# A change to a kernel

A Trainium2 kernel in raw Bass. Each change is traced through the code before it is run; then its result is given, and at the end why.

## The inputs

From the reference program:

~~~python
D_MODEL = 1024
BATCH = 1
SEQ = 256
DEPTH = 2
N_HEADS_A = 8
HEAD_DIM_A = 64
D_A = N_HEADS_A * HEAD_DIM_A
ATTN_PATTERNS = ((128, 1), (512, 4), (2048, 16))
ATTN_BLOCK = 128
NUM_BUCKETS = 32
MAX_DISTANCE = 2048
N_HEADS_M = 4
HEAD_DIM_M = 128
D_M = N_HEADS_M * HEAD_DIM_M
CONV_K = 4
MLSTM_CHUNK = 128
P_IN = 3 * D_A + 2 * D_M
D_FF = 2816
N_EXPERTS = 8
TOP_K = 2
D_FF_E = 3584
N_DENSE = (DEPTH + 1) // 2
N_MOE = DEPTH // 2
ALPHA = (2.0 * DEPTH) ** 0.25
BETA = (8.0 * DEPTH) ** -0.25
LN_EPS = 1e-5
CONV_CH = D_MODEL // 4
CONV_WIDTH = 31
MOBA_HEADS = 4
MOBA_HEAD_DIM = D_MODEL // 16
MOBA_WIDTH = MOBA_HEADS * MOBA_HEAD_DIM
MOBA_BLOCK = 256
MOBA_TOPK = 3
MOBA_Q_CHUNK = 64
GLA_HEADS = 4
GLA_WIDTH = D_MODEL // 2
GLA_DV = GLA_WIDTH // GLA_HEADS
GLA_DK = GLA_DV // 2
GLA_GATE_RANK = 16
GLA_TAU = 16.0
GLA_CHUNK = 32
MIX_WIDTH = CONV_CH + MOBA_WIDTH + GLA_WIDTH
FFN_CONV_WIDTH = 3
NORM_EPS = 1e-6
NEG_INF = -1e30
COL_A = 2 * CONV_CH
COL_B = 3 * MOBA_WIDTH
def setup_inputs(seed=0):
    out = dict(first_inputs(seed))
    for name, value in second_inputs(seed + 1).items():
        if name != "x":
            out[name + "_2"] = value
    return out
def setup_inputs(seed=0):
    import zlib
    import numpy as np
    out = dict(_drawn_inputs(seed))
    spreads = {}
    factors = {'b_gate': 8.0,
     'conv_b': 2.947,
     'm_norm_g': 6.485,
     'router_b': 7.921,
     'conv_b_2': 2.705,
     'conv_ln_b_2': 6.216,
     'gla_gate_b_2': 2.734,
     'ffn_conv_b_2': 3.057}
    for name, (base, spread) in spreads.items():
        noise = np.random.default_rng([zlib.crc32(name.encode()), seed]).standard_normal(out[name].shape)
        drawn = base * np.exp(spread * noise) if base else spread * noise
        out[name] = __import__('jax').numpy.asarray(drawn.astype(out[name].dtype))
    for name, factor in factors.items():
        out[name] = (out[name] * factor).astype(out[name].dtype)
    return out
~~~

## The kernel

This version passes the check below. Parts that the changes do not touch are left out, as marked.

~~~python
from contextlib import ExitStack
import numpy as np
import concourse.bass as bass
from concourse import mybir
ALU = mybir.AluOpType
ACT = mybir.ActivationFunctionType
F32 = mybir.dt.float32
F32R = mybir.dt.float32r
BF16 = mybir.dt.bfloat16
I32 = mybir.dt.int32
AX_X = mybir.AxisListType.X
P = 128
TT = 2
S = TT * P
D = 1024
KC = D // P
HALF = 512
NEG = -1e30
ALPHA = 4.0 ** 0.25
# ... lines 20 to 23 left out
HM, HDM = 4, 128
# ... lines 25 to 28 left out
E_N, D_FF_E = 8, 3584
# ... lines 30 to 33 left out
GCH = 32
# ... lines 35 to 44 left out
MOE_STEPS = D_FF_E // HALF
# ... lines 46 to 50 left out
MOE_UNIT0 = LAYER1_UNITS + MIX1_UNITS
# ... lines 52 to 62 stand in the diff
MERGE_UNITS = tuple((kind, c) for kind, n in (("ga", 4), ("gm", 4), ("a", 2), ("m", 2)) for c in range(n))
# ... lines 64 to 75 left out
OUT2_ROWS = (2, 3, 1, 0)
# ... lines 77 to 83 stand in the diff
BUCKET_W = 384
def constants():
    parts = {}
    def put(name, value):
        parts[name] = np.ascontiguousarray(np.broadcast_to(value, (P, np.shape(value)[-1] if np.ndim(value) else P)),
                                           dtype=np.float32)
# ... lines 90 to 100 left out
    put("causal", np.where(dist >= 0, 0.0, NEG))
    put("glamask", (p // GCH == j // GCH) & (p <= j))
# ... lines 103 to 108 stand in the diff
    exact = BUCKETS // 2
    log_b = exact + (np.log(np.maximum(u, exact).astype(np.float32) / exact) / np.log(2048 / exact)
# ... lines 111 to 116 left out
class Count:
    def __init__(self, const, terms=()):
        self.const, self.terms = const, tuple(terms)
    def __add__(self, n):
        if isinstance(n, Count):
            return Count(self.const + n.const, self.terms + n.terms)
        return Count(self.const + n, self.terms)
    def __mul__(self, n):
        return Count(self.const * n, [(r, k * n) for r, k in self.terms])
    def loop(self, register, step):
        if isinstance(register, int):
            return Count(self.const + register * step, self.terms)
        return Count(self.const, self.terms + ((register, step),))
    def value(self, scale=1, plus=0):
        out = self.const * scale + plus
        for register, k in self.terms:
            out = register * (k * scale) + out
        return out
    def turns(self, ring):
        assert all(k % ring == 0 for _, k in self.terms)
        return Count(self.const // ring, [(r, k // ring) for r, k in self.terms])
# ... lines 138 to 145 left out
def spread(ap, axis, n):
    ap = ap.unsqueeze(axis)
    shape = list(ap.shape)
    shape[axis] = n
    return ap.to_broadcast(shape)
def build(nc, A, out):
    ctx = ExitStack()
    with ctx:
# ... lines 154 to 160 stand in the diff
        w_lo = sb("w_lo", [P, SPL, UW], F32R)
        x = sb("x", [P, TT, D])
# ... lines 163 to 174 left out
        stat = sb("stat", [P, 256])
# ... lines 176 to 181 left out
        K = {}
        def const_tile(name, group, scope=None):
# ... lines 184 to 190 left out
        ident, ones = K["ident"], K["ones"]
        with ExitStack() as b1:
# ... lines 193 to 240 left out
            with ExitStack() as s:
# ... lines 242 to 244 left out
                hT_lo = sb("hT_lo", [P, 2, 2, S], F32R, scope=s)
# ... lines 246 to 263 stand in the diff
            with ExitStack() as s:
# ... lines 265 to 306 left out
        ps = ctx.enter_context(nc.psum_tensor("ps", [P, 8, HALF], F32))
# ... lines 308 to 312 left out
        def bank(b, *shape):
            n = int(np.prod(shape))
            v = ps[:, b:b + -(-n // HALF), :].rearrange("p b n -> p (b n)")[:, 0:n]
            if len(shape) == 2:
                v = v.rearrange("p (a b) -> p a b", a=shape[0])
            if len(shape) == 3:
                v = v.rearrange("p (a b c) -> p a b c", a=shape[0], b=shape[1])
            return v
# ... lines 321 to 323 left out
        def _(sp):
            def load(u, src, width):
                slot = u.const % RAW
                sp.wait_ge(S_.lo_ready, u.value(plus=1))
                dst = raw[:, slot, 0:width].rearrange("p (k n) -> p k n", k=src.shape[1])
                sp.dma_start(dst, src).then_inc(raw_landed[slot], 16)
            def columns(w, c0, n):
                return w.rearrange("(k p) n -> p k n", p=P)[:, :, c0:c0 + n]
            def feed_forward(u, w13, w2, steps):
# ... lines 333 to 341 left out
                pairs = (steps - 1) // 2
# ... lines 343 to 359 left out
            def expert_step(item, e, before, j):
                _, at = moe_step(item, j)
                for i in range(2):
                    load(at + i, expert_up(e, j, 0, i), UW)
                for i in range(2):
# ... lines 365 to 370 stand in the diff
                    for j in range(EARLY, MOE_STEPS):
                        expert_step(item, e, e, j)
# ... lines 373 to 378 stand in the diff
            sp.dma_start(onehot_sb[:], A["onehot"]).then_inc(S_.table_loaded, 16)
            sp.dma_start(relrow[:], A["rel_bias"]).then_inc(S_.table_loaded, 16)
            sp.dma_start(x[:], A["x"][0].rearrange("(t p) d -> p t d", p=P)).then_inc(S_.x_loaded, 16)
            for L in range(2):
                u = Count(0).loop(L, LAYER1_UNITS)
                w_in, w_gate = A["w_in"][L], A["w_gate"][L]
                for n, c in enumerate(IN1_COLS):
# ... lines 386 to 392 left out
                    if (L, n) == (0, 3):
                        sp.dma_start(cst_init[:], A["const3"]).then_inc(S_.start_loaded, 16)
                        sp.dma_start(cst1[:], A["const1"]).then_inc(S_.start_loaded, 16)
# ... lines 396 to 411 left out
            sp.wait_ge(S_.extra_ready, 1)
            extra = sp.value_load(extra_sb[0:1, 0:1], min_val=0, max_val=1)
            with sp.If(extra == 1):
# ... lines 415 to 420 stand in the diff
            for i in range(2):
                load(block2_units(extra) + (i - 2), expert_down(E_N - 1, MOE_STEPS - 1, i), UW)
# ... lines 423 to 430 left out
            for h in range(2):
                sp.wait_ge(S_.result_ready, h + 1)
                sp.dma_start(out[0].rearrange("(t p) d -> p t d", p=P)[:, :, h * HALF:(h + 1) * HALF],
                             xn[:, :, h * HALF:(h + 1) * HALF]).then_inc(S_.result_stored, 16)
            sp.wait_ge(S_.result_stored, 32)
        @block.gpsimd
        def _(pool):
# ... lines 438 to 443 left out
            pool.dma_start(bias_rows.rearrange("(h n) -> h n", h=HA), bvec[:]).then_inc(S_.rows_stored, 16)
            pool.wait_ge(S_.rows_stored, 16)
            for L in range(2):
# ... lines 447 to 464 left out
                    pool.wait_ge(S_.conv1_done, 1)
# ... lines 466 to 471 stand in the diff
                    for l in range(2):
# ... lines 473 to 475 left out
                if L:
                    pool.dma_start(x_rows.rearrange("(t p) d -> p t d", p=P), x[:]).then_inc(S_.rows_stored, 16)
                pool.dma_start(norm_gb[:, 0, :], over(A["ln_g"][L, 1], D)).then_inc(S_.norm_loaded, 16)
                pool.dma_start(norm_gb[:, 1, :], over(A["ln_b"][L, 1], D)).then_inc(S_.norm_loaded, 16)
# ... lines 480 to 483 left out
            extra = pool.value_load(extra_sb[0:1, 0:1], min_val=0, max_val=1)
# ... lines 485 to 492 stand in the diff
                pool.wait_ge(S_.xn_ready, L * 4 + 12)
# ... lines 494 to 521 left out
            pool.dma_start(norm_gb[:, 0, :], over(A["final_g_2"], D)).then_inc(S_.norm2_loaded, 16)
        @block.tensor
        def _(pe):
# ... lines 525 to 589 left out
            def feed_forward(u, steps, count, hh, hl, sig, xT):
# ... lines 591 to 615 left out
                pairs = (steps - 1) // 2
# ... lines 617 to 659 left out
            def mixer1(L, u):
# ... lines 661 to 703 left out
                def scores(tile, h, b, col):
                    rows = slice(64 * (h % 2), 64 * (h % 2) + 64)
# ... lines 706 to 843 left out
            def router():
                for k in range(KC):
                    if k % 2 == 0:
                        pe.wait_ge(S_.xT_lo_ready, 12 + (9 + k // 2))
# ... lines 848 to 859 stand in the diff
                for t in range(TT):
                    m = pe.matmul(ps[:, 7, 0:8], ones, chosen[:, t], start=t == 0, stop=t == TT - 1)
                m.then_inc(S_.slots_psum, 1)
            def experts():
# ... lines 864 to 871 left out
                def token_sums(item):
                    pe.wait_ge(S_.pick_ready, item.value(plus=1))
                    for t in range(TT):
                        m = pe.matmul(ps[:, 0, 0:1], pick[:, t, :], K["token"][:, t:t + 1], start=t == 0, stop=t == TT - 1)
                    m.then_inc(S_.token_psum, 1)
# ... lines 877 to 882 left out
                def up(at, b, tokens=None):
                    for i in range(2):
                        w = unit_parts(at + i, 4, HALF)
                        if tokens is not None:
                            pe.wait_ge(S_.xg_lo_ready, tokens.value(2, 1 + i))
# ... lines 888 to 896 left out
                def down_half(w, i, h, first, last, buf=0):
                    hT = [v[:, buf].rearrange("p c n -> p (c n)") for v in (hT_hi, hT_lo)]
                    for c in range(2):
                        m = product(ps[:, 4 + h, :], [v[:, (2 * i + c) * P:(2 * i + c + 1) * P] for v in hT],
                                    [v[:, c, h * HALF:(h + 1) * HALF] for v in w], first and (i, c) == (0, 0), last and (i, c) == (1, 1))
                    return m
# ... lines 903 to 911 left out
                def last_down(at, n):
                    pe.wait_ge(S_.heT_lo_ready, n.value(plus=1))
                    w = [unit_parts(at, 2, D)]
# ... lines 915 to 921 stand in the diff
                    pe.wait_ge(S_.silue_ready, n.value(plus=1))
                    up(at, 6, item if j == 0 else None)
                    hidden_T(n + -1)
                    up(at + 2, 2)
# ... lines 926 to 987 stand in the diff
# ... lines 988 to 1014 left out
                def within_chunks():
                    pe.wait_ge(S_.qkg_ready, L + 1)
# ... lines 1017 to 1029 stand in the diff
                    for n in range(NCH - 1):
                        rows = slice(GCH * (n % 4), GCH * (n % 4) + GCH)
                        for c in range(2):
                            for half in range(2):
# ... lines 1034 to 1040 stand in the diff
                        rows = slice(64 * (h % 2), 64 * (h % 2) + 64)
                        m = pe.matmul(ps[:, banks[h % 2], (h // 2) * n:(h // 2) * n + n], qbT[rows, h // 2, tile * P:(tile + 1) * P],
                                      kbT[rows, h // 2, 0:n], start=True, stop=True)
                    m.then_inc(S_.scores2, 1)
                def gla_out(heads):
                    for h in heads:
                        rows = slice(64 * (h % 2), 64 * (h % 2) + 64)
# ... lines 1048 to 1146 left out
            extra = pe.value_load(extra_sb[0:1, 0:1], min_val=0, max_val=1)
# ... lines 1148 to 1152 left out
        def _(act):
# ... lines 1154 to 1158 left out
            def used(u):
                act.wait_ge(S_.unit_used, u.value(plus=SPL + 1))
# ... lines 1161 to 1199 left out
            def feed_forward(u, steps, count, hh, sig, gated, lead):
                def step(j, at, odd, dyn, first=False, led=False):
                    if not first:
                        if not led:
                            split(at + 1)
                        split(at + 2)
                    gated(at, odd, dyn, [at + (2 if first else 3)] + ([at + 3] if first and lead else []))
                    act.wait_ge(sig["h_ready"], dyn.value(plus=3))
                    act.activation(hh[:, odd], sig["h"][:, odd].rearrange("p (c n) -> p c n", c=2), ACT.Copy)\
                       .then_inc(sig["h_hi_ready"], 1)
                step(0, u, 0, count, True)
                pairs = (steps - 1) // 2
# ... lines 1212 to 1235 left out
            def mixer1(L, u):
# ... lines 1237 to 1291 left out
                act.activation(stat[:, 24:32], ps[:, 2, 8:16], ACT.Exp, scale=-1.0).then_inc(S_.am_ready, 1)
# ... lines 1293 to 1309 left out
                def pT_pair(pair):
                    for h in (2 * pair, 2 * pair + 1):
# ... lines 1312 to 1314 left out
                        act.activation(pT1[:, h % 2], bank(3 + h % 2, 3, P), ACT.Copy).then_inc(S_.pT1_ready, 1)
# ... lines 1316 to 1345 left out
                for b in range(4):
                    act.wait_ge(S_.merged_ready, L * 4 + b + 1)
                    act.activation(xT_hi[:, 2 * b:2 * b + 2, :], ga[:, 2 * b:2 * b + 2, :], ACT.Copy).then_inc(S_.xT_hi_ready, 1)
# ... lines 1349 to 1354 left out
                x_parts(L * 8 + 4, 0, beta(2 * L))
# ... lines 1356 to 1364 stand in the diff
                        act.wait_ge(S_.xg_psum, item.value(2, b + 1))
                        act.activation(xg_hi[:, 4 * b:4 * b + 4, :], bank(b, 4, P), ACT.Copy).then_inc(S_.xg_hi_ready, 1)
# ... lines 1367 to 1369 left out
                def hidden_part(n, buf=0):
                    act.wait_ge(S_.heT_psum, n.value(plus=1))
# ... lines 1372 to 1378 stand in the diff
                    split(at + 2)
                    if j == 1 and follows:
                        expert_out(at + -1)
                    split(at + 3)
                    split(at + 4)
# ... lines 1384 to 1398 stand in the diff
                split(Count(MOE_UNIT0 + 4))
                for j in range(1, EARLY):
                    step(Count(0), j, False)
                act.wait_ge(S_.extra_ready, 1)
                extra = act.value_load(extra_sb[0:1, 0:1], min_val=0, max_val=1)
# ... lines 1404 to 1410 left out
                for j in range(EARLY, MOE_STEPS):
                    step(item, j, leads=False)
                n, at = moe_step(item + 1, 0)
                hidden_part(n + -1, 1)
                split(at + 1)
# ... lines 1416 to 1425 stand in the diff
                x_parts(L * 8 + 16, 4, scale=gain(2 * L))
# ... lines 1427 to 1438 left out
                act.activation(cols2[:], ps[:, 7, 0:252], ACT.Copy).then_inc(S_.p2_cols_ready, 1)
                act.wait_ge(S_.g16_psum, L + 1)
                act.activation(gT[:], ps[0:16, 6, 0:S], ACT.Copy).then_inc(S_.g16_ready, 1)
# ... lines 1442 to 1459 left out
                act.activation(cumT[:], cumT[:], ACT.Exp, scale=1.0 / TAU).then_inc(S_.gexp_ready, 1)
# ... lines 1461 to 1467 stand in the diff
                m.then_inc(S_.kd_ready, 1)
# ... lines 1469 to 1482 left out
                def pT_pair(pair):
                    for h in (2 * pair, 2 * pair + 1):
# ... lines 1485 to 1487 left out
                        act.activation(pT2[:, h % 2], bank(2 + h % 2, 3, P), ACT.Copy).then_inc(S_.pT2_ready, 1)
# ... lines 1489 to 1512 left out
                act.activation(yA_hi[:, 0:2, :], cvT[:], ACT.Copy).then_inc(S_.yT2_hi_ready, 1)
# ... lines 1514 to 1518 left out
            act.activation(stat[:, 0:1], ones[:, 0:1], ACT.Copy).then_inc(S_.hi_ready, RAW)
            act.wait_ge(S_.bvec_psum, 1)
            act.activation(bvec[:], ps[0:HA, 0, 0:BUCKET_W], ACT.Copy).then_inc(S_.bvec_ready, 1)
# ... lines 1522 to 1530 left out
            extra = act.value_load(extra_sb[0:1, 0:1], min_val=0, max_val=1)
# ... lines 1532 to 1540 left out
        def _(dve):
# ... lines 1542 to 1545 left out
            def used(u):
                dve.wait_ge(S_.unit_used, u.value(plus=SPL + 1))
# ... lines 1548 to 1575 left out
            def col(a, n=1):
                return stat[:, a:a + n]
# ... lines 1578 to 1648 left out
            def feed_forward(u, steps, count, hh, hl, sig, hidden, lead):
                def step(at, odd, dyn, first=False, led=False):
                    if not first:
                        if not led:
                            split(at + 1)
                        split(at + 2)
                    hidden(at, odd, dyn, [at + (2 if first else 3)] + ([at + 3] if first and lead else []))
                    dve.wait_ge(sig["h_hi_ready"], dyn.value(plus=1))
                    dve.tensor_tensor(hl[:, odd], sig["h"][:, odd].rearrange("p (c n) -> p c n", c=2),
                                      hh[:, odd].bitcast(F32), ALU.subtract).then_inc(sig["h_lo_ready"], 1)
                step(u, 0, count, True)
                pairs = (steps - 1) // 2
# ... lines 1661 to 1687 left out
            def mixer1(L, u):
# ... lines 1689 to 1748 left out
                dve.scalar_tensor_tensor(wt0[:, :, 0:P], mu[:, :, 0:P], -1.0, spread(K["future"], 1, HM), ALU.mult, ALU.add)
                dve.scalar_tensor_tensor(wt1[:], mu[:, :, P:S], -1.0, spread(K["future"], 1, HM), ALU.mult, ALU.add)\
# ... lines 1751 to 1776 left out
                pairs = [(t, h) for t in range(TT) for h in range(HM)]
# ... lines 1778 to 1816 left out
                for m_, (kind, c) in enumerate(MERGE_UNITS):
# ... lines 1818 to 1834 left out
                    if kind == "m":
                        for half in range(2):
# ... lines 1837 to 1844 left out
                            dve.tensor_tensor(ga[:, q, :], ga[:, q, :], gm[:, q, :], ALU.add).then_inc(S_.merged_ready, 1)
# ... lines 1846 to 1867 left out
            def router():
# ... lines 1869 to 1872 left out
                pairs = [cmp2[:, i].rearrange("p t (e j) -> p t e j", e=E_N) for i in range(2)]
                dve.tensor_tensor(pairs[0], other, own, ALU.is_gt)
                dve.tensor_tensor(pairs[1], other, own, ALU.is_equal)
# ... lines 1876 to 1888 stand in the diff
                dve.tensor_tensor(rt[:, 3], rt[:, 1], bank(5, TT, E_N), ALU.mult)
# ... lines 1890 to 1893 left out
                    m = dve.tensor_scalar(pick[:, t, :], K["iota"], slot_of[:, t, 0:1], None, ALU.is_equal)
# ... lines 1895 to 1898 left out
                dve.tensor_scalar(extra_sb[:], stat[0:1, 102:103], float(P), 1.0, ALU.is_gt, ALU.mult).then_inc(S_.extra_ready, 1)
                dve.tensor_scalar(slot_of[:, :, E_N:2 * E_N], slot_of[:, :, 0:E_N], float(P), None, ALU.subtract)
                dve.memset(slot_of[:, :, 2 * E_N:], -1.0)
                dve.memset(gate_of[:, :, 2 * E_N:], 0.0)
# ... lines 1903 to 1909 stand in the diff
                dve.drain()
                dve.reciprocal(col(100, 2), col(100, 2))
                dve.drain()
                dve.tensor_tensor(rt[:, 0], rt[:, 0], spread(col(100, 2), 2, E_N), ALU.mult)
# ... lines 1914 to 1921 stand in the diff
                    for t in range(TT):
                        m = dve.tensor_scalar(pick[:, t, :], K["iota"], slot_of[:, t, bass.ds(at, 1)], None, ALU.is_equal)
                    m.then_inc(S_.pick_ready, 1)
                def tokens(item):
                    for b in range(2):
                        dve.wait_ge(S_.xg_hi_ready, item.value(2, b + 1))
                        dve.tensor_tensor(xg_lo[:, 4 * b:4 * b + 4, :], bank(b, 4, P), xg_hi[:, 4 * b:4 * b + 4, :].bitcast(F32),
                                          ALU.subtract).then_inc(S_.xg_lo_ready, 1)
# ... lines 1930 to 1932 left out
                def hidden_part(n, buf=0):
# ... lines 1934 to 1948 stand in the diff
                        split(at + 1)
                    if j == MOE_STEPS - 1 and leads:
# ... lines 1951 to 1974 stand in the diff
                    split(Count(MOE_UNIT0 + n))
                dve.wait_ge(S_.silue_ready, 2)
# ... lines 1977 to 1982 stand in the diff
                    for j in range(EARLY, MOE_STEPS):
                        step(item, j)
# ... lines 1985 to 1987 left out
                for j in range(EARLY, MOE_STEPS):
                    step(item, j, leads=False)
                n, at = moe_step(item + 1, 0)
                hidden_part(n + -1, 1)
# ... lines 1992 to 2002 stand in the diff
                    half_stats(t, h)
            def mixer2(L, u):
# ... lines 2005 to 2047 left out
                dve.tensor_tensor(w16_lo[:], w16[:], w16_hi[:].bitcast(F32), ALU.subtract).then_inc(S_.w16_split, 1)
# ... lines 2049 to 2080 left out
                dve.drain()
# ... lines 2082 to 2088 stand in the diff
                ahead(5)
# ... lines 2090 to 2096 stand in the diff
                        if n == 0:
                            m = dve.tensor_copy(st8[:, 1, c, :], step)
# ... lines 2099 to 2123 left out
                dve.scalar_tensor_tensor(col(96, 8), var, RMS_EPS, col(104, 8), ALU.add, ALU.add).then_inc(S_.sqrt2_in, 1)
# ... lines 2125 to 2143 left out
                dve.tensor_tensor(cvT[:], cvT[:], conv_part[:], ALU.add).then_inc(S_.conv_ready, 1)
# ... lines 2145 to 2152 left out
                dve.tensor_scalar(col(112, 8), col(112, 8), RMS_EPS, None, ALU.add).then_inc(S_.sqrt2_in, 1)
# ... lines 2154 to 2170 left out
                dve.tensor_scalar(agT[:, 0, :], ps[:, 7, S:2 * S], 1.0 / S, LN_EPS, ALU.mult, ALU.add).then_inc(S_.sqrt2_in, 1)
# ... lines 2172 to 2234 left out
            extra = dve.value_load(extra_sb[0:1, 0:1], min_val=0, max_val=1)
# ... lines 2236 to 2261 left out
    A = {name: nc.dram_tensor(f"in_{name}", a.shape, mybir.dt.from_np(a.dtype), kind="ExternalInput").ap()
         for name, a in arrays.items()}
# ... lines 2264 to 2267 left out
~~~

## The check

Each version is built for the chip and then run in the instruction-level simulator with its race detector on. The run must end, and the outputs must be finite and agree with the reference within bounds. A version can fail by a data race, a semaphore race, a deadlock, NaN or inf, wrong values, a read of memory that it has not written, or a refusal by the build. The simulator fills memory that was never written with NaN and refuses most reads of bytes that still belong to an earlier tile. The race detector takes semaphore waits and drains, with what follows from them, as order. Queue order serves between TensorE's matmuls and transposes, except in the row-tile case below; on another engine it does not order a compute instruction's write after an earlier compute instruction's read, whatever the distance. It also counts as data races, when nothing orders them, two engines on one PSUM bank and 32-partition quadrant, reads included; two matmuls from different row tiles of one tiling mode into one bank and quadrant; and two Pool instructions in which different Q7 cores both read or both write the same 16 partitions, the cores being counted from each operand's start partition. A wait on an engine's compute instruction covers its earlier compute instructions. Most reads of SBUF or PSUM bytes last written under another tensor's name are refused, padding included.

## Change 1, to the kernel above

~~~diff
--- before.py
+++ after.py
@@ -52,11 +52,9 @@
 BLOCK2_UNIT0 = 2 * MIX1_UNITS + STEP * DENSE_STEPS + E_N * EXPERT_UNITS
 assert LAYER1_UNITS % RAW == 0 and LAYER2_UNITS % RAW == 0 and EXPERT_UNITS % RAW == 0
 EARLY = 5
-PUT_STEP, DISPATCH_STEP = 4, 5
-SCATTERED = {1: (0,), 2: (1, 2), 3: (3,)}
+STORE_STEP, PICK_STEP = 2, 5
 QUARTERS = ((0, 0), (0, 1), (1, 0), (1, 1))
 NORM_ORDER = ((0, 0), (1, 0), (0, 1), (1, 1))
-QUARTER_BANKS = (0, 1, 3, 0)
 def moe_step(item, j):
     n = item * MOE_STEPS + j
     return n, n * EXPERT_STEP + (MOE_UNIT0 - 2)
@@ -77,7 +75,7 @@
 OUT2_BANKS = (1, 2, 5, 6)
 GATE_COL = 2304
 CONST = {"ident": P, "ones": P}
-CONST1 = {"before": P, "future": P, "iota": P, "lower": E_N * E_N, "token": TT}
+CONST1 = {"before": P, "future": P, "iota": P, "lower": E_N * E_N, "token": TT, "outrow": 2 * E_N}
 CONST2 = {"glamask": P, "reset": S, "causal": S}
 CONST_INIT = {"winmask": S, "flip": P}
 GROUPS = (CONST, CONST1, CONST2, CONST_INIT)
@@ -103,6 +101,7 @@
     put("reset", np.broadcast_to((np.arange(S) % GCH != 0), (P, S)))
     put("iota", np.broadcast_to(j, (P, P)))
     put("token", p + P * np.arange(TT)[None, :])
+    put("outrow", S + P * np.arange(2 * E_N))
     e = np.arange(E_N)
     put("lower", np.broadcast_to((e[None, :] < e[:, None]).reshape(1, -1), (P, E_N * E_N)))
     u = np.maximum(S - 1 - np.arange(BUCKET_W), 0)
@@ -154,7 +153,8 @@
         def sb(name, shape, dt=F32, scope=None):
             return (scope or ctx).enter_context(nc.sbuf_tensor(name, shape, dt))
         S_ = Signals(nc, ctx)
-        x_rows = nc.dram_tensor("x_rows", (S, D), F32, kind="Internal").ap()
+        rows = nc.dram_tensor("rows", (S + 2 * E_N * P, D), F32, kind="Internal").ap()
+        x_rows, out_rows = rows[0:S], rows[S:].rearrange("(i p) d -> i p d", p=P)
         bias_rows = nc.dram_tensor("bias_rows", (HA * BUCKET_W,), F32, kind="Internal").ap()
         raw = sb("raw", [P, RAW, UW])
         w_hi = sb("w_hi", [P, SPL, UW], F32R)
@@ -246,18 +246,21 @@
                 slot_of = sb("slot_of", [P, TT, 2 * E_N + 1], scope=s)
                 gate_of = sb("gate_of", [P, TT, 2 * E_N + 1], scope=s)
                 pick = sb("pick", [P, TT, P], scope=s)
-                put = sb("put", [P, TT, P], F32R, scope=s)
+                put = sb("put", [P, TT, P], scope=s)
                 xg_hi = sb("xg_hi", [P, KC, P], F32R, scope=s)
                 xg_lo = sb("xg_lo", [P, KC, P], F32R, scope=s)
-                eo_hi = sb("eo_hi", [P, D], F32R, scope=s)
-                eo_lo = sb("eo_lo", [P, D], F32R, scope=s)
+                eo = sb("eo", [P, D], scope=s)
+                er = sb("er", [P, D], scope=s)
                 y_sum = sb("y_sum", [P, TT, D], scope=s)
                 xr = sb("xr", [P, D], scope=s)
                 token_of = sb("token_of", [P, 1], I32, scope=s)
+                share = sb("share", [P, 2, TT], scope=s)
+                which = sb("which", [P, 2, TT], I32, scope=s)
                 lg8 = sb("lg8", [E_N, S], scope=s)
                 lg = sb("lg", [P, TT, E_N], scope=s)
                 cmp2 = sb("cmp2", [P, 2, TT, E_N * E_N], scope=s)
                 rt = sb("rt", [P, 6, TT, E_N], scope=s)
+                valid, vals, same = [cmp2[:, 0, :, 2 * E_N * i:2 * E_N * (i + 1)] for i in range(3)]
         with ExitStack() as b2:
             cst2 = const_tile("cst2", CONST2, b2)
             cols2 = sb("cols2", [P, 252], scope=b2)
@@ -365,6 +368,9 @@
                     load(at + (2 + i), expert_up(e, j, 1, i), UW)
                 for i in range(2):
                     load(at + (4 + i), expert_down(before, (j - 1) % MOE_STEPS, i), UW)
+            def store_out(item, rows_of):
+                sp.wait_ge(S_.eo_ready, item.value(plus=2))
+                sp.dma_start(rows_of, eo[:]).then_inc(S_.eo_stored, 16)
             def expert_pass(item0):
                 with sp.Fori(0, E_N - 1) as e:
                     item = Count(item0).loop(e, 1)
@@ -373,6 +379,8 @@
                     expert_step(item + 1, e + 1, e, 0)
                     for j in range(1, EARLY):
                         expert_step(item + 1, e + 1, e + 1, j)
+                        if j == STORE_STEP:
+                            store_out(item, out_rows[item0:item0 + E_N][e])
                 for j in range(EARLY, MOE_STEPS):
                     expert_step(Count(item0 + E_N - 1), E_N - 1, E_N - 1, j)
             sp.dma_start(cst[:], A["const0"]).then_inc(S_.ident_loaded, 16)
@@ -415,6 +423,8 @@
                 expert_step(Count(E_N), 0, E_N - 1, 0)
                 for j in range(1, EARLY):
                     expert_step(Count(E_N), 0, 0, j)
+                    if j == STORE_STEP:
+                        store_out(Count(E_N - 1), out_rows[E_N - 1])
                 expert_pass(E_N)
             with sp.Else():
                 sp.nop()
@@ -466,6 +476,9 @@
                 pool.dma_start(norm_gb[:, 0, :], over(A["ln_g"][L, 0], D)).then_inc(S_.norm_loaded, 16)
                 pool.dma_start(norm_gb[:, 1, :], over(A["ln_b"][L, 0], D)).then_inc(S_.norm_loaded, 16)
                 if L == 0:
+                    for at in range(S + (E_N - 1) * P, S + 2 * E_N * P, S):
+                        n = min(S, S + 2 * E_N * P - at)
+                        pool.dma_start(rows[at:at + n], A["x"][0, 0:n]).then_inc(S_.rows_stored, 16)
                     column = lambda dst, v: pool.dma_start(dst, v.rearrange("(c p) -> p c", p=P), allow_slow_non_contiguous=True)                        .then_inc(S_.beta_loaded, 16)
                     for n, v in enumerate((A["ln_b"][0, 0], A["ln_b"][0, 1], A["ln_b"][1, 0])):
                         column(beta(n), v)
@@ -485,8 +498,30 @@
             with pool.Fori(0, extra * E_N + (E_N - 1)) as e:
                 pool.wait_ge(S_.token_ready, Count(0).loop(e, 1).value(plus=1))
                 pool.sem_inc(S_.gather_begun, 1)
-                pool.wait_ge(S_.rows_stored, 32)
+                pool.wait_ge(S_.rows_stored, 112)
                 pool.indirect_dma_start(xr[:], None, x_rows, bass.IndirectOffsetOnAxis(token_of[:], 0)).then_inc(S_.rows_gathered, 16)
+            pool.tensor_scalar(y_sum[:], x[:], ALPHA, None, ALU.mult)
+            pool.wait_ge(S_.eo_stored, Count(E_N - 1).loop(extra, E_N).value(16))
+            pool.sem_inc(S_.gather_begun, 1)
+            pool.wait_ge(S_.which_ready, 1)
+            pairs = [(t, i) for t in range(TT) for i in range(2)]
+            into = [(xr, er)[i] for _, i in pairs]
+            landed = (S_.xr_gathered, S_.er_gathered)
+            def gather(q):
+                t, i = pairs[q]
+                pool.indirect_dma_start(into[q][:], None, rows, bass.IndirectOffsetOnAxis(which[:, i, t:t + 1], 0))\
+                    .then_inc(landed[i], 16)
+            gather(0)
+            gather(1)
+            for q, (t, i) in enumerate(pairs):
+                pool.wait_ge(landed[i], 16 * (t + 1))
+                pool.tensor_scalar(into[q][:], into[q][:], share[:, i, t:t + 1], None, ALU.mult)
+                pool.drain()
+                m = pool.tensor_tensor(y_sum[:, t, :], y_sum[:, t, :], into[q][:], ALU.add)
+                pool.drain()
+                if q < 2:
+                    gather(q + 2)
+            m.then_inc(S_.y_ready, 1)
             pool.wait_ge(S_.xn_ready, 10)
             pool.dma_start(cst2[:], A["const2"]).then_inc(S_.norm2_loaded, 16)
             for L in range(2):
@@ -848,12 +883,12 @@
                     m = product(ps[0:E_N, 4, 0:S], [v[:, k, :] for v in (rw_hi, rw_lo)], [v[:, k, :] for v in (xT_hi, xT_lo)],
                                 k == 0, k == KC - 1)
                 m.then_inc(S_.logits_psum, 1)
-                pe.wait_ge(S_.lg8_ready, 1)
+                pe.wait_ge(S_.router_acted, 1)
                 for t in range(TT):
                     m = pe.transpose(ps[:, 6, E_N * t:E_N * (t + 1)], lg8[:, t * P:(t + 1) * P], ident[0:E_N, 0:E_N])
                 m.then_inc(S_.logits_psum, 1)
                 busy_while_norm(3, 24)
-                pe.wait_ge(S_.chosen_ready, 1)
+                pe.wait_ge(S_.ranked, 2)
                 chosen = rt[:, 1]
                 pe.matmul(ps[:, 5, 0:16], K["before"], chosen.rearrange("p t e -> p (t e)"), start=True, stop=False)
                 pe.matmul(ps[:, 5, 8:16], ones, chosen[:, 0], start=False, stop=True).then_inc(S_.slots_psum, 1)
@@ -915,7 +950,7 @@
                     down_half(w[0], 0, 0, False, True, 1)
                     down_half(w[0], 0, 1, False, True, 1).then_inc(S_.unit_used, 1)
                     w.append(unit_parts(at + 1, 2, D))
-                    down_half(w[1], 1, 0, False, True, 1).then_inc(S_.eo_psum, 1)
+                    down_half(w[1], 1, 0, False, True, 1).then_inc(S_.last_psum, 1)
                     down_half(w[1], 1, 1, False, True, 1).then_inc(S_.unit_used, 1)
                 def step(item, j, ends=False, leads=False):
                     n, at = moe_step(item, j)
@@ -926,62 +961,47 @@
                     if leads:
                         rows_T(item + 1)
                     if j == 1:
-                        pe.wait_ge(S_.eo_lo_ready, item.value(plus=1))
+                        pe.wait_ge(S_.eo_ready, item.value(plus=1))
                     down(at + 4, n + -1, first=j == 1, last=j == 0, between=(lambda: hidden_T(n)) if ends else None)
                 def put_T(item):
-                    pe.wait_ge(S_.put_ready, item.value(plus=1))
                     for t in range(TT):
                         m = pe.transpose(ps[:, 3, t * P:(t + 1) * P], pick[:, t, :], ident)
-                    m.then_inc(S_.put_psum, 1)
+                    m.then_inc(S_.last_psum, 1)
                 def scatter(quarter, b):
                     t, h = quarter
-                    pe.matmul(ps[:, b, :], put[:, t, :], eo_hi[:, h * HALF:(h + 1) * HALF], start=True, stop=False)
-                    pe.matmul(ps[:, b, :], put[:, t, :], eo_lo[:, h * HALF:(h + 1) * HALF], start=False, stop=True)\
+                    pe.matmul(ps[:, b, :], put[:, t, :], eo[:, h * HALF:(h + 1) * HALF], start=True, stop=True)\
                       .then_inc(S_.y_psum, 1)
-                def early(item):
-                    for j in range(1, EARLY):
-                        step(item + 1, j)
-                        for q in SCATTERED.get(j, ()):
-                            if q == 0:
-                                pe.wait_ge(S_.put_ready, item.value(plus=2))
-                                pe.wait_ge(S_.eo_lo_ready, item.value(plus=2))
-                                pe.wait_ge(S_.y_added, item.value(4, 1))
-                            if q == 3:
-                                pe.wait_ge(S_.y_added, item.value(4, 2))
-                            scatter(QUARTERS[q], QUARTER_BANKS[q])
-                        if j == PUT_STEP:
-                            put_T(item + 1)
                 def late(item, last):
                     for j in range(EARLY, MOE_STEPS):
                         ends = j == MOE_STEPS - 1
                         step(item, j, last and ends, ends and not last)
-                        if j == DISPATCH_STEP and not last:
-                            pe.wait_ge(S_.y_added, item.value(4, 1))
-                            token_sums(item + 1)
+                        if j == PICK_STEP:
+                            if last:
+                                put_T(item)
+                            else:
+                                token_sums(item + 1)
                 dispatch(Count(0))
                 pe.wait_ge(S_.silue_ready, 1)
                 up(Count(MOE_UNIT0), 6, Count(0))
                 up(Count(MOE_UNIT0 + 2), 2)
                 for j in range(1, EARLY):
                     step(Count(0), j)
-                    if j == PUT_STEP:
-                        put_T(Count(0))
                 pe.wait_ge(S_.extra_ready, 1)
                 extra = pe.value_load(extra_sb[0:1, 0:1], min_val=0, max_val=1)
                 with pe.Fori(0, extra * E_N + (E_N - 1)) as e:
                     item = Count(0).loop(e, 1)
                     late(item, False)
-                    step(item + 1, 0)
-                    early(item)
+                    for j in range(EARLY):
+                        step(item + 1, j)
                 item = Count(E_N - 1).loop(extra, E_N)
                 late(item, True)
                 n, at = moe_step(item + 1, 0)
                 last_down(at, n + -1)
-                pe.wait_ge(S_.put_ready, item.value(plus=2))
-                pe.wait_ge(S_.y_added, item.value(4, 1))
+                pe.wait_ge(S_.last_ready, 1)
                 for q in range(4):
                     if q % 2 == 0:
-                        pe.wait_ge(S_.eo_lo_ready, item.value(plus=2 + q // 2))
+                        pe.wait_ge(S_.last_ready, 2 + q // 2)
+                        pe.wait_ge(S_.last_lo_ready, 1 + q // 2)
                     scatter(NORM_ORDER[q], q)
             def mixer2(L, u):
                 busy_while_norm(6, 10 if L else 120)
@@ -1017,13 +1037,13 @@
                     for t in range(TT):
                         for c in range(2):
                             m = pe.transpose(ps[:, 2, (2 * t + c) * P:(2 * t + c + 1) * P], kdT[:, c, t * P:(t + 1) * P], ident)
-                    m.then_inc(S_.kd_psum, 1)
+                    m.then_inc(S_.memory2_psum, 1)
                     for h in range(GH):
                         rows = slice(64 * (h % 2), 64 * (h % 2) + 64)
                         for t in range(TT):
                             m = pe.matmul(bank(3 + h % 2, 2, TT, P)[:, h // 2, t, :], kgT[rows, h // 2, t * P:(t + 1) * P],
                                           qgT[rows, h // 2, t * P:(t + 1) * P], start=True, stop=True)
-                    m.then_inc(S_.at_psum, 1)
+                    m.then_inc(S_.memory2_psum, 1)
                 def state_steps():
                     pe.wait_ge(S_.kd_ready, L + 1)
                     pe.wait_ge(S_.at_ready, L + 1)
@@ -1034,7 +1054,7 @@
                                 h = 2 * c + half
                                 m = pe.matmul(bank(4 + n % 4, 2, 2, GDV)[:, n // 4, c, :], kdz[rows, 2 * (n // 4) + c, half, :],
                                               vc[rows, n // 4, h * GDV:(h + 1) * GDV], start=half == 0, stop=half == 1)
-                    m.then_inc(S_.ds_psum, 1)
+                    m.then_inc(S_.memory2_psum, 1)
                 def scores(tile, banks):
                     n = P * (tile + 1)
                     for h in range(HB):
@@ -1356,9 +1376,9 @@
             def router():
                 split(Count(MOE_UNIT0 + 2))
                 act.wait_ge(S_.logits_psum, 1)
-                act.activation(lg8[:], ps[0:E_N, 4, 0:S], ACT.Copy).then_inc(S_.lg8_ready, 1)
-                act.wait_ge(S_.rexp_in, 1)
-                act.activation(rt[:, 0], rt[:, 0], ACT.Exp).then_inc(S_.rexp_out, 1)
+                act.activation(lg8[:], ps[0:E_N, 4, 0:S], ACT.Copy).then_inc(S_.router_acted, 1)
+                act.wait_ge(S_.ranked, 1)
+                act.activation(rt[:, 0], rt[:, 0], ACT.Exp).then_inc(S_.router_acted, 1)
             def experts():
                 def tokens(item):
                     for b in range(2):
@@ -1372,7 +1392,7 @@
                     act.activation(hT_hi[:, buf], ps[:, 7, :].rearrange("p (c n) -> p c n", c=2), ACT.Copy).then_inc(S_.heT_hi_ready, 1)
                 def expert_out(last_unit):
                     used(last_unit)
-                    act.activation(eo_hi[:], bank(4, D), ACT.Copy).then_inc(S_.eo_hi_ready, 1)
+                    act.activation(eo[:], bank(4, D), ACT.Copy).then_inc(S_.eo_ready, 1)
                 def step(item, j, follows=True, leads=True):
                     n, at = moe_step(item, j)
                     split(at + 1)
@@ -1384,15 +1404,18 @@
                     hidden_part(n + -1)
                     silu(at)
                     split(at + 5)
-                    if j == PUT_STEP + 1:
-                        act.wait_ge(S_.put_psum, item.value(plus=1))
-                        act.activation(put[:], bank(3, TT, P), ACT.Copy).then_inc(S_.put_ready, 1)
-                    if j == MOE_STEPS - 1 and leads:
-                        used(at + 3)
-                        tokens(item + 1)
+                    if j == EARLY - 1 and follows:
+                        act.wait_ge(S_.eo_stored, item.value(16))
+                    if j == MOE_STEPS - 1:
+                        if leads:
+                            used(at + 3)
+                            tokens(item + 1)
+                        else:
+                            act.wait_ge(S_.last_psum, 1)
+                            act.activation(put[:], bank(3, TT, P), ACT.Copy).then_inc(S_.last_ready, 1)
                     split(at + 6)
                 act.activation(stat[:, 5:6], ones[:, 0:1], ACT.Copy).then_inc(S_.silue_ready, 1)
-                act.activation(stat[:, 7:8], ones[:, 0:1], ACT.Copy).then_inc(S_.put_ready, 1)
+                act.activation(stat[:, 7:8], ones[:, 0:1], ACT.Copy).then_inc(S_.eo_ready, 1)
                 tokens(Count(0))
                 split(Count(MOE_UNIT0 + 3))
                 silu(Count(MOE_UNIT0))
@@ -1416,10 +1439,11 @@
                 split(at + 2)
                 for h in range(2):
                     if h == 0:
-                        act.wait_ge(S_.eo_psum, 1)
+                        act.wait_ge(S_.last_psum, 2)
                     else:
                         used(at + 1)
-                    act.activation(eo_hi[:, h * HALF:(h + 1) * HALF], ps[:, 4 + h, :], ACT.Copy).then_inc(S_.eo_hi_ready, 1)
+                    q = slice(h * HALF, h * HALF + 256)
+                    act.activation(eo[:, q], ps[:, 4 + h, 0:256], ACT.Copy).then_inc(S_.last_ready, 1)
                 split(at + 3)
             def mixer2(L, u):
                 square_roots(8 * L, QUARTERS if L else NORM_ORDER)
@@ -1461,7 +1485,7 @@
                 ahead(5)
                 out(5, vc[:, :, 256:512], bank(1, TT, 256))
                 act.wait_ge(S_.zeroed2, L + 1)
-                act.wait_ge(S_.kd_psum, L + 1)
+                act.wait_ge(S_.memory2_psum, L * 3 + 1)
                 for half in range(2):
                     cols = slice(64 * half, 64 * half + 64)
                     m = act.activation(kdz[:, :, half, cols], bank(2, 4, P)[:, :, cols], ACT.Copy)
@@ -1876,13 +1900,13 @@
                 dve.reduce_max(col(100, 2), lg[:], AX_X)
                 dve.drain()
                 dve.tensor_tensor(cmp2[:, 1], cmp2[:, 1], spread(K["lower"], 1, TT), ALU.mult)
-                dve.tensor_tensor(rt[:, 0], lg[:], spread(col(100, 2), 2, E_N), ALU.subtract).then_inc(S_.rexp_in, 1)
+                dve.tensor_tensor(rt[:, 0], lg[:], spread(col(100, 2), 2, E_N), ALU.subtract).then_inc(S_.ranked, 1)
                 dve.drain()
                 dve.tensor_tensor(cmp2[:, 0], cmp2[:, 0], cmp2[:, 1], ALU.add)
                 dve.drain()
                 dve.reduce_sum(rt[:, 2], pairs[0], AX_X)
                 dve.drain()
-                dve.tensor_scalar(rt[:, 1], rt[:, 2], 2.0, None, ALU.is_lt).then_inc(S_.chosen_ready, 1)
+                dve.tensor_scalar(rt[:, 1], rt[:, 2], 2.0, None, ALU.is_lt).then_inc(S_.ranked, 1)
                 dve.drain()
                 dve.tensor_scalar(rt[:, 4], rt[:, 1], 4.0 * S, -4.0 * S, ALU.mult, ALU.add)
                 dve.wait_ge(S_.slots_psum, 1)
@@ -1903,7 +1927,7 @@
                 dve.drain()
                 split(Count(MOE_UNIT0 + 2))
             def gates():
-                dve.wait_ge(S_.rexp_out, 1)
+                dve.wait_ge(S_.router_acted, 2)
                 dve.tensor_tensor(rt[:, 0], rt[:, 0], rt[:, 1], ALU.mult)
                 dve.drain()
                 dve.reduce_sum(col(100, 2), rt[:, 0], AX_X)
@@ -1914,8 +1938,36 @@
                 dve.drain()
                 for b in range(2):
                     dve.tensor_copy(gate_of[:, :, b * E_N:(b + 1) * E_N], rt[:, 0])
-                dve.tensor_scalar(y_sum[:], x[:], ALPHA, None, ALU.mult).then_inc(S_.y_added, 1)
-                dve.drain()
+                dve.drain()
+            def places():
+                slots = slot_of[:, :, 0:2 * E_N]
+                dve.tensor_scalar(valid, slots, 0.0, None, ALU.is_ge)
+                dve.tensor_scalar(same, slots, float(P), None, ALU.is_lt)
+                dve.tensor_scalar(col(103), col(102), float(P), None, ALU.is_gt)
+                dve.drain()
+                dve.tensor_tensor(valid, valid, same, ALU.mult)
+                dve.tensor_tensor(vals, slots, spread(K["outrow"], 1, TT), ALU.add)
+                dve.drain()
+                dve.memset(valid[:, :, 2 * E_N - 1:], 0.0)
+                dve.tensor_scalar(valid[:, :, E_N - 1:E_N], valid[:, :, E_N - 1:E_N], col(103), None, ALU.mult)
+                dve.drain()
+                dve.tensor_tensor(vals, vals, valid, ALU.mult)
+                dve.tensor_tensor(valid, valid, gate_of[:, :, 0:2 * E_N], ALU.mult)
+                dve.drain()
+                dve.reduce_max(col(104, 2), vals, AX_X)
+                dve.reduce_sum(col(106, 2), vals, AX_X)
+                dve.drain()
+                dve.tensor_tensor(col(106, 2), col(106, 2), col(104, 2), ALU.subtract)
+                dve.drain()
+                for i in range(2):
+                    dve.tensor_tensor(same, vals, spread(col(104 + 2 * i, 2), 2, 2 * E_N), ALU.is_equal)
+                    dve.tensor_copy(which[:, i, :], col(104 + 2 * i, 2))
+                    dve.drain()
+                    dve.tensor_tensor(same, same, valid, ALU.mult)
+                    dve.drain()
+                    m = dve.reduce_sum(share[:, i, :], same, AX_X)
+                    dve.drain()
+                m.then_inc(S_.which_ready, 1)
             def experts():
                 def tokens_of(item):
                     at = item.value()
@@ -1934,15 +1986,6 @@
                     dve.wait_ge(S_.heT_hi_ready, n.value(plus=1))
                     dve.tensor_tensor(hT_lo[:, buf], ps[:, 7, :].rearrange("p (c n) -> p c n", c=2), hT_hi[:, buf].bitcast(F32),
                                       ALU.subtract).then_inc(S_.heT_lo_ready, 1)
-                def expert_out(item):
-                    dve.wait_ge(S_.eo_hi_ready, item.value(plus=1))
-                    dve.tensor_tensor(eo_lo[:], bank(4, D), eo_hi[:].bitcast(F32), ALU.subtract).then_inc(S_.eo_lo_ready, 1)
-                def add(item, q):
-                    dve.wait_ge(S_.y_psum, item.value(4, q + 1))
-                    t, h = QUARTERS[q]
-                    y = y_sum[:, t, h * HALF:(h + 1) * HALF]
-                    dve.scalar_tensor_tensor(y, ps[:, QUARTER_BANKS[q], :], gate_of[:, t, bass.ds(item.value(), 1)], y,
-                                             ALU.mult, ALU.add).then_inc(S_.y_added, 1)
                 def step(item, j, follows=True, leads=True):
                     n, at = moe_step(item, j)
                     if j != 1 or follows:
@@ -1951,24 +1994,17 @@
                         dve.wait_ge(S_.token_psum, item.value(plus=1))
                         dve.tensor_copy(token_of[:], ps[:, 0, 0:1]).then_inc(S_.token_ready, 1)
                     split(at + 2)
-                    if j == 1 and follows:
-                        expert_out(item + -1)
                     split(at + 3)
                     split(at + 4)
                     hidden_part(n + -1)
                     split(at + 5)
-                    if follows:
-                        for q in SCATTERED.get(j - 1, ()):
-                            add(item + -1, q)
                     dve.wait_ge(S_.silue_ready, n.value(plus=2))
                     hidden(at)
-                    if j == PUT_STEP + 1 and leads:
-                        dve.wait_ge(S_.put_psum, item.value(plus=1))
+                    if j == PICK_STEP and leads:
                         tokens_of(item + 1)
                     if j == MOE_STEPS - 1 and leads:
                         tokens(item + 1)
                     split(at + 6)
-                dve.memset(stat[:, 6:7], 0.0).then_inc(S_.eo_lo_ready, 1)
                 tokens(Count(0))
                 gates()
                 for n in range(3, 6):
@@ -1977,6 +2013,8 @@
                 hidden(Count(MOE_UNIT0))
                 for j in range(1, EARLY):
                     step(Count(0), j, False)
+                    if j == 1:
+                        places()
                 extra = dve.value_load(extra_sb[0:1, 0:1], min_val=0, max_val=1)
                 with dve.Fori(0, extra * E_N + (E_N - 1)) as e:
                     item = Count(0).loop(e, 1)
@@ -1992,11 +2030,15 @@
                 split(at + 1)
                 split(at + 2)
                 for h in range(2):
-                    dve.wait_ge(S_.eo_hi_ready, item.value(plus=1 + h))
-                    q = slice(h * HALF, (h + 1) * HALF)
-                    dve.tensor_tensor(eo_lo[:, q], ps[:, 4 + h, :], eo_hi[:, q].bitcast(F32), ALU.subtract).then_inc(S_.eo_lo_ready, 1)
+                    if h == 0:
+                        dve.wait_ge(S_.last_psum, 2)
+                    else:
+                        used(at + 1)
+                    q = slice(h * HALF + 256, (h + 1) * HALF)
+                    dve.tensor_copy(eo[:, q], ps[:, 4 + h, 256:]).then_inc(S_.last_lo_ready, 1)
+                dve.wait_ge(S_.y_ready, 1)
                 for q, (t, h) in enumerate(NORM_ORDER):
-                    dve.wait_ge(S_.y_psum, item.value(4, q + 1))
+                    dve.wait_ge(S_.y_psum, q + 1)
                     dve.scalar_tensor_tensor(quarter(t, h), ps[:, q, :], gate_of[:, t, bass.ds(item.value(), 1)],
                                              y_sum[:, t, h * HALF:(h + 1) * HALF], ALU.mult, ALU.add)
                     dve.drain()
@@ -2082,7 +2124,7 @@
                 for j in range(4):
                     dve.tensor_copy(qgm[:].rearrange("p c t j n -> p (c t) j n")[:, :, j, GCH * j:GCH * (j + 1)],
                                     qcT[:].rearrange("p c (t n) -> p (c t) n", t=TT)[:, :, GCH * j:GCH * (j + 1)])
-                dve.wait_ge(S_.at_psum, L + 1)
+                dve.wait_ge(S_.memory2_psum, L * 3 + 2)
                 for q in range(2):
                     m = dve.tensor_tensor(atT[:, q::2], bank(3 + q, 2, TT, P), spread(spread(K["glamask"], 1, TT), 1, 2), ALU.mult)
                 m.then_inc(S_.at_ready, 1)
@@ -2090,7 +2132,7 @@
                 convolve(2)
                 ahead(6)
                 convolve(1)
-                dve.wait_ge(S_.ds_psum, L + 1)
+                dve.wait_ge(S_.memory2_psum, L * 3 + 3)
                 for n in range(NCH - 1):
                     for c in range(2):
                         step = bank(4 + n % 4, 2, 2, GDV)[:, n // 4, c, :]
~~~

### Trace

**Step 1. The diff in order.**
- Constants: `PUT_STEP`, `SCATTERED` and `QUARTER_BANKS` go. `STORE_STEP` 2, `PICK_STEP` 5 and const `outrow` (16 columns) come.
- DRAM: `rows` is (256 + 2048) x 1024, with `x_rows` and `out_rows` as views of it.
- SBUF: `put` becomes F32, `eo` and `er` replace `eo_hi` and `eo_lo`, `share` and `which` are new, and `valid`, `vals`, `same` are views of `cmp2[:, 0]`.
- SP: `store_out` waits `eo_ready` and increments `eo_stored`.
- Pool: five fill DMAs, `rows_stored` 112, the `y_sum` scaling, four gathers and adds, `y_ready`.
- PE: `router_acted` and `ranked` replace three names; `last_psum` is new; `put_T` moves to the last item; `scatter` is one matmul; the early scatters go; mixer2 uses `memory2_psum`.
- ACT: `expert_out` writes `eo`, there is a wait on `eo_stored`, `put` is copied at the end, and the final output is copied as columns 0:256 of banks 4 and 5.
- DVE: `places()` is new, `add` and `expert_out` go, the final output is copied as columns 256:512 of banks 4 and 5, and `memory2_psum` waits are used.

**Step 2. Do the DRAM fills cover what can be gathered?** `range(S + (E_N - 1) * P, S + 2 * E_N * P, S)` is range(1152, 2304, 256): 1152, 1408, 1664, 1920, 2176, five DMAs, the last with n = 128. With the bias row and the x rows that is 7 x 16 = 112, the number in `pool.wait_ge(S_.rows_stored, 112)`. Items 0 to 6 are always stored by SP. Every row of `rows` has a writer.

**Step 3. Store counts.** ACT's seed makes `eo_ready` 1. Item 0's output makes it 2, and `store_out` waits `item.value(plus=2)` = 2. A middle item 3 waits 5. Without extra, items 0..6 are stored, so `eo_stored` = 112, and Pool waits (E_N - 1) x 16 = 112. With extra, 7 + 1 + 7 = 15 stores give 240, and Pool waits (7 + 8) x 16 = 240. ACT's reuse guard at j = 4 of item k waits 16k, meaning stores 0..k-1, ahead of item k's write of `eo`. Within one semaphore only one store is in flight, because the next `eo_ready` needs that guard. These counts agree.

**Step 4. Router semaphores.** ACT increments `router_acted` for `lg8` (1) and for Exp (2). PE waits 1 and DVE waits 2. DVE increments `ranked` at the subtraction (1) and at `chosen` (2). ACT waits 1 and PE waits 2. Each of the two has one incrementing engine, in a fixed order. `memory2_psum` gets three increments per layer, all from PE: the waits are 3L+1, 3L+2 and 3L+3. For L = 1 these are 4, 5 and 6, which is right.

**Step 5. Values in `places()`.** Item i has rows 256 + 128i + slot, as `outrow` gives. With slot 5 in item 2 and slot 9 in item 6, `vals` holds 517 and 1033. The maximum is 1033, and sum minus maximum is 517. If one of the two is the last item, its `valid` is zeroed and the second index is 0. Row 0 is finite, and `same` times `valid` gives share 0. Item 7 is masked by `col(103)` only without extra. The arithmetic holds.

**Step 6. Hazards inside `places()`.** The lines are:
`dve.tensor_tensor(vals, vals, valid, ALU.mult)`
`dve.tensor_tensor(valid, valid, gate_of[:, :, 0:2 * E_N], ALU.mult)`
`dve.drain()`
The first reads `valid`, cmp2[:, 0, :, 0:16]. The second writes the same bytes on the same engine. Does anything order that write after the read? The drain stands only after both, and no semaphore wait is between them. By the check's rule queue order on VectorE does not order a write after an earlier read. This is a data race on every run. Elsewhere in the function the loop over i has its drain after `reduce_sum` and before `same` is rewritten, so only this pair is open.

**Step 7. Pool's combination.** `gather(0)` fills `xr` and `gather(1)` fills `er`. For q = 0 the wait is `xr_gathered` 16, then scale, drain, add, drain, and `gather(2)` rewrites `xr` after the drain. For q = 2 the wait is 32. The `y_sum` write is drained before the first add reads it. `which` and `share` are covered by `which_ready`, incremented on the last `reduce_sum`, which covers earlier DVE work. All operands of the compute instructions are SBUF, as GpSimd needs.

**Step 8. The last output.** PE: `put_T` makes `last_psum` 1, and `last_down` makes it 2 after `down_half(w[1], 1, 0, ...)`, which ends bank 4. ACT for h = 0:
`act.wait_ge(S_.last_psum, 2)` then `act.activation(eo[:, q], ps[:, 4 + h, 0:256], ACT.Copy)`.
DVE for h = 0:
`dve.wait_ge(S_.last_psum, 2)` then `dve.tensor_copy(eo[:, q], ps[:, 4 + h, 256:])`.
Both read bank 4 on all four quadrants, at different columns. Is there a wait from one to the other? The removed code had DVE wait on `eo_hi_ready`, which ACT's copy incremented. The new code increments `last_ready` and `last_lo_ready`, and only PE waits on those. Nothing orders the two reads. The Trainium skill's PSUM page says that disjoint columns of a bank and quadrant still collide, a ScalarE read with a VectorE read included. For h = 1 both use `used(at + 1)` and read bank 5, with the same result.

**Step 9. Remaining places.** PE waits `last_ready` 1, 2, 3 and `last_lo_ready` 1, 2; ACT gives three and DVE two, so no deadlock shows. `scatter` takes F32 `put` and F32 `eo`, both plain float32. q = 3 writes bank 3 after ACT's read of `put` there, ordered by `last_ready`. The final DVE waits on `y_psum` run from 1 to 4 for four scatters, and `y_ready` has one increment. Growth of SBUF is small: `er` and `eo` take the place of two tensors of the same size.

**Step 10. Weighing.** The counts and values close, and no deadlock or build refusal is seen. Two unordered pairs stand: the rewrite of `valid` after its read in step 6, met first, and the ACT and DVE reads of banks 4 and 5 in step 8. Neither depends on the schedule or on unseen lines. The forecast is that the race detector reports a data race.

Verdict before the run: it fails with a data race (chance of passing: 4 in 100).

### Result

The version failed with a data race.

~~~text
PsumBankConflict: PSUM bank conflict (core 0): Activation READ(ps) and the earlier DVE READ(ps) both use PSUM bank 4, partitions 0-31, and nothing orders them: the earlier instruction is DVE instruction #959 and engine Activation is only synchronized with DVE instructions through #957.
Prior Instruction I-12713 : DVE TensorCopy wait:S[last_psum]>=2 out=[dt.float32@eo_set+256:[[1024, 128], [1, 256]]] in=[dt.float32@ps_set+2304:[[4096, 128], [1, 256]]]  update:S[last_lo_ready]++1
Current Instruction I-10701 : ACT Activation wait:S[last_psum]>=2 out=[dt.float32@eo_set:[[1024, 128], [1, 256]]] in=[dt.float32@ps_set+2048:[[4096, 128], [1, 256]], 0, 1, 0] func=ActivationFunctionType.Copy  update:S[last_ready]++1
~~~

## Trying a fix

Step 8: DVE #959 (h = 0, columns 256:512) and ACT both wait only `last_psum` 2 and read bank 4. Activation knows DVE through #957 only. Making DVE wait `last_ready` orders banks 4 and 5. A drain also closes step 6's unreported `valid` pair.

~~~diff
--- before.py
+++ after.py
@@ -1953,4 +1953,5 @@
                 dve.drain()
                 dve.tensor_tensor(vals, vals, valid, ALU.mult)
+                dve.drain()
                 dve.tensor_tensor(valid, valid, gate_of[:, :, 0:2 * E_N], ALU.mult)
                 dve.drain()
@@ -2035,4 +2036,5 @@
                     else:
                         used(at + 1)
+                    dve.wait_ge(S_.last_ready, 2 + h)
                     q = slice(h * HALF + 256, (h + 1) * HALF)
                     dve.tensor_copy(eo[:, q], ps[:, 4 + h, 256:]).then_inc(S_.last_lo_ready, 1)
~~~

ACT's `put` copy and two output copies raise `last_ready` to 1, 2 and 3, so DVE's waits for 2 and 3 place its reads after ACT's on banks 4 and 5. ACT waits for no DVE copy in that loop, so no cycle appears. The drain separates the read and rewrite of `valid`. No count or space changes. What remains is a fault hidden later, in the final sums or in left-out lines; passing is likely. Chance of passing: 82 in 100.

The patched version passed the check.

The pass confirms that the waits on `last_ready` 2 and 3 cure the conflict in the check; the version was not run on a chip. ACT's and DVE's copies of the same half no longer overlap, while the column split stays. The new drain was not tested alone, so the pass does not show that the `valid` pair needed it.

## Why change 1 failed

The rule is bank and 32-partition quadrant, not address, and it counts two reads: the check states it, and so does the Trainium skill's PSUM page. Before the change DVE's wait on `eo_hi_ready`, which ACT's copy incremented, kept the reads apart. A chip could be harmed too: that page measured such reads raising `PSUM_COLLISION`, mostly with wrong data. The failing version was not run on a chip.

The trace in hindsight. The forecast was right, and step 8 decided it. Step 1 is false where it says that on PE `router_acted` and `ranked` replace three names: on PE they replace two, `lg8_ready` and `chosen_ready`, and over all engines four, with `rexp_in` and `rexp_out`. Step 6 is false where it says "This is a data race on every run": `places()` runs well before the last output, yet the failing run reported the step 8 pair and not this one. Step 10 is false in counting the `valid` pair as a second fault under the check, "met first". Why the run did not report that pair is not shown; the patched version has a drain there, so its pass does not test it.

To carry over. When an evacuation of PSUM is divided between ScalarE and VectorE, check that concurrent shares lie in different banks or quadrants; disjoint columns of one bank and quadrant still collide where no wait puts one share after the other, reads included.
